# A change to a kernel

A Trainium2 kernel in Tile for eight cores. Each change is traced through the code before it is run; then its result is given, and at the end why.

## The inputs

From the reference program:

~~~python
D_MODEL = 1024
BATCH = 1
SEQ = 256
DEPTH = 2
CHUNK = 64
N_MIXERS = 2
DA_HEADS = 8
DA_HEAD_DIM = 64
DA_V_DIM = 2 * DA_HEAD_DIM
DA_PROJ = 3 * DA_HEADS * 2 * DA_HEAD_DIM
Q_BLOCK = 128
GLA_HEADS = 4
GLA_KEY_WIDTH = D_MODEL // 2
GLA_VAL_WIDTH = D_MODEL
GLA_DK = GLA_KEY_WIDTH // GLA_HEADS
GLA_DV = GLA_VAL_WIDTH // GLA_HEADS
GLA_PROJ = 2 * GLA_KEY_WIDTH + 2 * GLA_VAL_WIDTH
GLA_GATE_RANK = 16
GLA_TAU = 16.0
FFN_DIM = 2816
N_EXPERTS = 8
TOP_K = 2
EXPERT_DIM = 3584
EXPERT_BLOCK = 256
NORM_EPS = 1e-6
kernel_name = "hybrid_diffattn_gla_moe_adaln_encoder"
_drawn_inputs = setup_float32
def setup_float32(seed: int = 0) -> dict:
    key = jax.random.key(0)
    ks = iter(jax.random.split(key, 40))
    n_a = (DEPTH + 1) // 2
    n_b = DEPTH // 2
    D = D_MODEL
    def nrm(shape, scale):
        return jax.random.normal(next(ks), shape, jnp.float32) * scale
    def gain(shape):
        return 1.0 + nrm(shape, 0.05)
    return {
        "x": nrm((BATCH, SEQ, D), 1.0),
        "c": nrm((BATCH, D), 1.0),
        "ada_w": nrm((DEPTH, D, 6 * D), D ** -0.5),
        "ada_b": nrm((DEPTH, 6 * D), 0.02),
        "norm1_g": gain((DEPTH, D)),
        "norm2_g": gain((DEPTH, D)),
        "da_w_in": nrm((n_a, D, DA_PROJ), D ** -0.5),
        "da_q_gain": gain((n_a, 2, DA_HEAD_DIM)),
        "da_k_gain": gain((n_a, 2, DA_HEAD_DIM)),
        "da_lam_q1": nrm((n_a, DA_HEAD_DIM), 0.1),
        "da_lam_k1": nrm((n_a, DA_HEAD_DIM), 0.1),
        "da_lam_q2": nrm((n_a, DA_HEAD_DIM), 0.1),
        "da_lam_k2": nrm((n_a, DA_HEAD_DIM), 0.1),
        "da_subln_g": gain((n_a, DA_V_DIM)),
        "da_w_out": nrm((n_a, DA_HEADS * DA_V_DIM, D), (DA_HEADS * DA_V_DIM) ** -0.5),
        "gla_w_in": nrm((n_b, D, GLA_PROJ), D ** -0.5),
        "gla_w_a1": nrm((n_b, D, GLA_GATE_RANK), D ** -0.5),
        "gla_w_a2": nrm((n_b, GLA_GATE_RANK, GLA_KEY_WIDTH), GLA_GATE_RANK ** -0.5),
        "gla_b_a": nrm((n_b, GLA_KEY_WIDTH), 0.1),
        "gla_out_g": gain((n_b, GLA_DV)),
        "gla_w_out": nrm((n_b, GLA_VAL_WIDTH, D), GLA_VAL_WIDTH ** -0.5),
        "ffn_w1": nrm((n_a, D, FFN_DIM), D ** -0.5),
        "ffn_w3": nrm((n_a, D, FFN_DIM), D ** -0.5),
        "ffn_w2": nrm((n_a, FFN_DIM, D), FFN_DIM ** -0.5),
        "moe_router": nrm((n_b, D, N_EXPERTS), D ** -0.5),
        "moe_w1": nrm((n_b, N_EXPERTS, D, EXPERT_DIM), D ** -0.5),
        "moe_w3": nrm((n_b, N_EXPERTS, D, EXPERT_DIM), D ** -0.5),
        "moe_w2": nrm((n_b, N_EXPERTS, EXPERT_DIM, D), EXPERT_DIM ** -0.5),
    }
def setup_float32(seed=0):
    import zlib
    import numpy as np
    out = dict(_drawn_inputs(seed))
    spreads = {}
    factors = {'da_k_gain': 3.006, 'da_lam_q1': 6.995, 'da_lam_k1': 8.0}
    for name, (base, spread) in spreads.items():
        noise = np.random.default_rng([zlib.crc32(name.encode()), seed]).standard_normal(out[name].shape)
        drawn = base * np.exp(spread * noise) if base else spread * noise
        out[name] = __import__('jax').numpy.asarray(drawn.astype(out[name].dtype))
    for name, factor in factors.items():
        out[name] = (out[name] * factor).astype(out[name].dtype)
    return out
def setup_inputs():
    return {k: jnp.asarray(v).astype(jnp.bfloat16) for k, v in setup_float32(0).items()}
~~~

## The kernel

This version passes the check below. Parts that the changes do not touch are left out, as marked.

~~~python
import contextlib
import numpy as np
import ml_dtypes
import concourse.bass as bass
from concourse import mybir
from concourse.dve_ops import TENSOR_ADD_SAT, TENSOR_MUL_SAT
BF = mybir.dt.bfloat16
F32 = mybir.dt.float32
I32 = mybir.dt.int32
U32 = mybir.dt.uint32
ACT = mybir.ActivationFunctionType
ALU = mybir.AluOpType
AX = mybir.AxisListType
EPS = 1e-6
FMAX = float(np.finfo(np.float32).max)
ALL = ("core_a", "core_b", "hbm")
def input_shard_spec():
    return {
        "ada_w": (None, None, ALL),
        "ada_b": (None, ALL),
        "da_w_out": (None, None, ALL),
        "gla_w_a2": (None, None, ("core_a", "core_b")),
# ... lines 23 to 29 left out
def _core_table():
    tab = np.zeros((8, 81), np.float32)
    for c in range(8):
        h = c // 4
        tab[c, 0:8] = np.eye(8)[c]
        tab[c, 8:16] = np.arange(8) ^ h
        e = np.arange(8) ^ h
        tab[c, 80] = -2.0 ** (-8.0 * (c + 1) / 8)
        tab[c, 16:80] = (e[None, :] < e[:, None]).astype(np.float32).reshape(64)
    return tab
def kernel(tc, ins, outs):
    nc = tc.nc
    V, S, T, G = nc.vector, nc.scalar, nc.tensor, nc.gpsimd
    ET = mybir.EngineType
    groups = [list(range(8))]
    core_d = nc.inline_tensor(_core_table(), "core_tab")
    def rsqrt_big(out, in_):
        S.activation(out, in_, ACT.Ln, bias=epsc[0:out.shape[0], :])
        S.activation(out, out, ACT.Exp, scale=-0.5)
    def rsqrt(out, in_):
        rsqrt_big(out, in_)
    def sync_dep(a, b):
        tc.add_manual_dep(
            a.ins, b.ins.name,
            mybir.DependencyInfo(mybir.DependencyClass.Sync, mybir.DependencyReason.DATA),
            reason="pace")
    with contextlib.ExitStack() as es:
        cp = es.enter_context(tc.sbuf_pool(name="const", bufs=1))
# ... lines 58 to 60 left out
        def wa(shape):
            return wpa.tile(shape, BF, name="wa", tag="wa")
        def wb(shape):
            return wpb.tile(shape, BF, name="wb", tag="wb")
        recv01 = rp.tile([128, 2, 2048], BF, name="recv01")
        recv2 = rp.tile([128, 8, 256], BF, name="recv2")
        recv = [recv01[:, 0, :].rearrange("p (r f) -> p r f", r=8),
                recv01[:, 1, :].rearrange("p (r f) -> p r f", r=8), recv2[:]]
        rmod = [rp.tile([128, 8, 6], F32, name=f"rmod{i}") for i in range(2)]
        rst_ = [rp.tile([128, 8, 2], F32, name=f"rst{i}") for i in range(2)]
        rmisc = rp.tile([128, 8, 26], F32, name="rmisc")
# ... lines 72 to 76 left out
        def bcast(out, in_, pat="R p f -> S p R f"):
            sem = next(semi)
            inc = cc.remote_dma_broadcast_einops(out, in_, remote_sem=sem, repeat=pat, sizes={"b": 8} if "b" in pat else None)
            cc.wait_inc(sem, inc, acquire=[out])
        def a2a(out, in_):
            sem = next(semi)
            inc = cc.remote_dma_broadcast_einops(out, in_, remote_sem=sem, rearrange="R p S f -> S p R f")
            cc.wait_inc(sem, inc, acquire=[out])
        es.enter_context(tc.manual_schedule(engines={ET.PE, ET.Activation, ET.DVE, ET.Pool, ET.SP}))
        es2 = contextlib.ExitStack()
        wk = es2.enter_context(tc.sbuf_pool(name="work", bufs=1))
        pp = es2.enter_context(tc.psum_pool(name="ps", bufs=8))
        def ps(shape, dt=F32):
            return pp.tile(shape, dt, name="p", tag="p")
        def warm(n, alloc=None):
            w = (alloc or ps)([128, 512])
            for _ in range(n):
                T.matmul(w[:], idb, cst[:, 0:512], start=True, stop=True)
        hist = []
        pace = [1900.0]
        def load(out, in_, run=1024):
            i = nc.sync.dma_start(out=out, in_=in_)
            size = 2
            for d in out.shape:
                size *= d
            t_, j = 0.0, len(hist) - 1
            while j >= 0 and t_ < pace[0]:
                t_ += hist[j][1]
                j -= 1
            if j >= 0:
                sync_dep(i, hist[j][0])
            hist.append((i, size / 335.0 * (1.0 if run >= 512 else 2.0)))
        def gate(op, i):
            if i < len(hist):
                sync_dep(hist[i][0], op)
        S.preload_act_table_set("natural_log_exp_and_others")
        pid = nc.sync.partition_id()
        vpid = V.partition_id()
        vpar = vpid % 2
        vofs = [vpar * 128, 128 - vpar * 128]
        crow = cp.tile([8, 128], BF, name="crow")
        nc.sync.dma_start(out=crow[:], in_=ins["c"][0].rearrange("(k p) -> k p", p=128))
        cst = cp.tile([128, 1024], BF, name="cst")
        xt = wk.tile([128, 2, 1024], BF, name="xt", tag="t4b")
        idb, gmaskt, tri, bd64 = (cst[:, i * 128:i * 128 + 128] for i in range(4))
        rstm, iota1 = cst[:, 512:768], cst[:, 768:1024]
        rows = cp.tile([128, 128], BF, name="rows")
        G.memset(rows[:], 0.0)
        G.memset(idb, 1.0)
        G.affine_select(idb, idb, [[1, 128]], ALU.is_equal, 0.0, base=0, channel_multiplier=-1)
        S.dma_start(out=rows[8:24, :], in_=ins["norm1_g"].rearrange("l (k p) -> (l k) p", p=128))
        S.dma_start(out=rows[24:40, :], in_=ins["norm2_g"].rearrange("l (k p) -> (l k) p", p=128))
        S.dma_start(out=rows[40:52, :], in_=ins["ada_b"].rearrange("l (k p) -> (l k) p", p=128))
        G.dma_start(out=rows[52:53, :], in_=ins["da_q_gain"].rearrange("a m d -> a (m d)"))
        G.dma_start(out=rows[53:54, :], in_=ins["da_k_gain"].rearrange("a m d -> a (m d)"))
        G.dma_start(out=rows[54:55, :], in_=ins["da_subln_g"][:, :])
        G.dma_start(out=rows[56:57, :], in_=ins["gla_b_a"][:, :])
        G.memset(cst[:, 128:384], 1.0)
        G.affine_select(gmaskt, gmaskt, [[1, 128]], ALU.is_ge, 0.0, base=0, channel_multiplier=-1)
        G.memset(gmaskt[0:64, 64:128], 0.0)
        G.affine_select(tri, tri, [[1, 128]], ALU.is_gt, 0.0, base=0, channel_multiplier=-1)
        G.memset(bd64, 0.0)
        for o in (0, 64):
            G.memset(bd64[o:o + 64, o:o + 64], 1.0 / 64)
        G.memset(rstm, 1.0)
        G.memset(cst[:, 512:768:64], 0.0)
        G.iota(iota1, [[1, 256]], base=1, channel_multiplier=0, allow_small_or_imprecise_dtypes=True)
        bias = cp.tile([128, 2, 256], BF, name="bias")
        dneg = wk.tile([128, 2, 256], BF, name="dneg")
        G.iota(bias[:], [[128, 2], [-1, 256]], base=0, channel_multiplier=1, allow_small_or_imprecise_dtypes=True)
        G.iota(dneg[:], [[-128, 2], [1, 256]], base=0, channel_multiplier=-1, allow_small_or_imprecise_dtypes=True)
        adab_v = [ins["ada_w"][l].rearrange("(k p) n -> p k n", p=128) for l in range(2)]
        ada_t = []
        def ada(layer):
            a, b = wa([128, 8, 512]), wb([128, 8, 256])
            for k in range(0, 8, 2):
                load(a[:, k:k + 2, :], adab_v[layer][:, k:k + 2, 0:512])
                load(b[:, k:k + 2, :], adab_v[layer][:, k:k + 2, 512:768])
            ada_t.append((a, b))
        for b in range(2):
            load(xt[:, b, :], ins["x"][0][b * 128:b * 128 + 128, :])
        ada(0)
        outg = cp.tile([128, 1], BF, name="outg")
        nc.sync.dma_start(out=outg[:], in_=ins["gla_out_g"][0, bass.ds((pid % 2) * 128, 128)].rearrange("(p a) -> p a", a=1))
        core = cp.tile([128, 81], F32, name="core")
        nc.sync.dma_start(out=core[:], in_=core_d[bass.ds(pid, 1), :].broadcast_to([128, 81]))
        oneh, iota8p, ordm = core[:, 0:8], core[:, 8:16], core[:, 16:80].rearrange("p (a b) -> p a b", a=8)
        lamt = cp.tile([128, 4, 64], BF, name="lamt")
        for i, nm in enumerate(["da_lam_q1", "da_lam_k1", "da_lam_q2", "da_lam_k2"]):
            G.dma_start(out=lamt[:, i, :], in_=ins[nm][0:1, :].broadcast_to([128, 64]))
        daw = ins["da_w_in"][0].rearrange("(k p) (j n) -> p k j n", p=128, j=3)
        wqkv = wb([128, 8, 3, 128])
        for j in range(3):
            load(wqkv[:, :, j, :], daw[:, :, j, bass.ds(pid * 128, 128)], 256)
        xown = wk.tile([128, 2, 128], BF, name="xown")
        f1, f3 = wb([128, 8, 384]), wb([128, 8, 384])
        for t_, nm in ((f1, "ffn_w1"), (f3, "ffn_w3")):
            G.memset(t_[:, :, 352:384], 0.0)
        f2 = wb([128, 3, 1024])
        G.memset(f2[96:128, 2, :], 0.0)
        wog = wb([128, 3, 8, 128])
        wdo, gr, wgo = wog[:, 0], wog[:, 1], wog[:, 2]
        load(wdo, ins["da_w_out"][0].rearrange("(p k) n -> p k n", p=128))
        ada(1)
        for t_, nm in ((f1, "ffn_w1"), (f3, "ffn_w3")):
            for k in (0, 2, 4, 6):
                load(t_[:, k:k + 2, 0:352], ins[nm][0].rearrange("(k p) n -> p k n", p=128)[:, k:k + 2, :])
        for k in range(2):
            load(f2[:, k, :], ins["ffn_w2"][0][k * 128:k * 128 + 128, :])
        load(f2[0:96, 2, :], ins["ffn_w2"][0][256:352, :])
        gw = ins["gla_w_in"][0].rearrange("(k p) n -> p k n", p=128)
        hd = pid // 2
        par = pid % 2
        gq = wa([128, 8, 512])
        wa1 = cp.tile([128, 8, 16], BF, name="wa1")
        load(wa1[:], ins["gla_w_a1"][0].rearrange("(k p) n -> p k n", p=128), 32)
        wa2 = cp.tile([16, 128], BF, name="wa2")
        load(wa2[:], ins["gla_w_a2"][0])
        for o in (0, 512):
            for k in (0, 4):
                load(gq[:, k:k + 4, o // 4:o // 4 + 128], gw[:, k:k + 4, bass.ds(hd * 128 + o, 128)], 256)
        for k in (0, 2, 4, 6):
            load(gq[:, k:k + 2, 256:512], gw[:, k:k + 2, bass.ds(hd * 256 + 1024, 256)])
        for k in (0, 4):
            load(gr[:, k:k + 4, :], gw[:, k:k + 4, bass.ds(pid * 128 + 2048, 128)], 256)
        load(wgo, ins["gla_w_out"][0].rearrange("(p k) n -> p k n", p=128))
        wr = cp.tile([128, 8], BF, name="wr")
        load(wr[:], ins["moe_router"][0])
        h4 = pid // 4
        c4 = pid % 4
        mw1 = ins["moe_w1"][0].rearrange("e (k p) n -> p (e k) n", p=128)
        mw3 = ins["moe_w3"][0].rearrange("e (k p) n -> p (e k) n", p=128)
        mw2 = ins["moe_w2"][0].rearrange("e h d -> (e h) d")
        nbk = [4 if p % 2 == 0 else 3 for p in range(8)]
        mw = [[None] * 3 for _ in range(8)]
        def moe_load(p, q):
            nb = nbk[p]
            e = p + h4 if p % 2 == 0 else p - h4
            col = c4 * 512 if nb == 4 else c4 * 384 + 2048
            if q < 2:
                t_ = wa([128, 8, 512]) if nb == 4 else wb([128, 8, 384])
                src = (mw1, mw3)[q]
                for k in range(0, 8, 2):
                    load(t_[:, k:k + 2, :], src[:, bass.ds(e * 8 + k, 2), bass.ds(col, nb * 128)])
            else:
                t_ = wa([128, 4, 1024]) if nb == 4 else wb([128, 3, 1024])
                if p == 7:
                    for c0, c1 in ((0, 512), (512, 768), (768, 1024)):
                        load(t_[:, :, c0:c1], ins["moe_w2"][0].rearrange("e (a h) d -> h (e a) d", h=128)[
                            :, bass.ds(e * 28 + c4 * 3 + 16, 3), c0:c1])
                for k in range(nb if p != 7 else 0):
                    load(t_[:, k, :], mw2[bass.ds(e * 3584 + col + k * 128, 128), :])
            mw[p][q] = t_
        for p, q in [(0, 0), (0, 1), (0, 2), (1, 0), (1, 1), (1, 2), (2, 0), (2, 1), (2, 2), (3, 0), (4, 0), (4, 1),
                     (3, 1), (3, 2), (5, 0), (4, 2), (5, 1),
                     (6, 0), (6, 1), (5, 2), (6, 2), (7, 0), (7, 1), (7, 2)]:
            moe_load(p, q)
        epsc = cp.tile([128, 1], F32, name="epsc")
        V.memset(epsc[:], EPS)
        lnsc = cp.tile([128, 1], F32, name="lnsc")
        V.memset(lnsc[:], float(-0.5 * np.log(128.0)))
        on256 = cp.tile([128, 128], BF, name="on256")
        V.memset(on256[:], 1.0 / 256)
        ones = cp.tile([128, 128], BF, name="ones")
        V.memset(ones[:], 1.0)
        onk = cp.tile([128, 1], BF, name="onk")
        V.memset(onk[:], 1.0 / 1024)
        onf = cp.tile([128, 1], F32, name="onf")
        V.memset(onf[:], 1.0)
        qz = wk.tile([128, 2, 256], BF, name="qz")
        V.memset(qz[:], 0.0)
        kdv = wk.tile([128, 4, 128], BF, name="kdv")
        V.memset(kdv[:], 0.0)
        pc = ps([128, 8], BF)
        T.transpose(pc[:], crow[:], idb[0:8, 0:8])
        ce = cp.tile([128, 8], F32, name="ce")
        S.activation(ce[:], pc[:], ACT.Exp, scale=-1.0)
        V.tensor_scalar(ce[:], ce[:], 1.0, None, ALU.add)
        V.reciprocal(ce[:], ce[:])
        V.tensor_mul(ce[:], pc[:], ce[:])
        chl = cp.tile([128, 8, 2], BF, name="chl")
        V.tensor_copy(chl[:, :, 0], ce[:])
        V.tensor_sub(chl[:, :, 1], ce[:], chl[:, :, 0])
        V.tensor_tensor(bias[:], bias[:], dneg[:], ALU.max)
        pr = ps([128, 128], BF)
        T.transpose(pr[:], rows[:], idb)
        vec = cp.tile([128, 64], F32, name="vec")
        V.tensor_copy(vec[:], pr[:, 0:64])
        adab = [vec[:, 40:46], vec[:, 46:52]]
        ssq = cp.tile([128, 2], F32, name="ssq")
        junk = wk.tile([128, 1024], BF, name="junk")
        for b in range(2):
            S.activation(junk[:], xt[:, b, :], ACT.Square, scale=1.0 / 32, accum_out=ssq[:, b:b + 1])
        rsqrt(ssq[:], ssq[:])
        def mods_mm(layer):
            a, b = ada_t[layer]
            pm = ps([128, 6, 2])
            for k in range(8):
                for i in range(6):
                    w = a[:, k, i * 128:i * 128 + 128] if i < 4 else b[:, k, (i - 4) * 128:(i - 3) * 128]
                    T.matmul(pm[:, i, :], w, chl[:, k, :], start=k == 0 and i == 0, stop=k == 7 and i == 5)
            m = cp.tile([128, 6], F32, name=f"mod{layer}")
            V.tensor_add(m[:], pm[:, :, 0], adab[layer])
            gate(V.tensor_add(m[:], pm[:, :, 1], m[:]), (12, 999)[layer])
            bcast(rmod[layer][:], m[:])
        nown = cp.tile([128, 4], F32, name="nown")
        def own6(src, out, n, nm):
            t_ = cp.tile([128, n, 8], F32, name=nm)
            V.tensor_tensor(t_[:], src.rearrange("p (j r) -> p j r", r=8), oneh[:, None, :].to_broadcast([128, n, 8]), ALU.mult)
            V.reduce_sum(out, t_[:], axis=AX.X)
        def gscale(layer, which):
            al = rmod[layer][:].rearrange("p r f -> p (r f)")
            g = cp.tile([128, 8], F32, name=f"gs{which}_{layer}")
            o = 8 if which == 1 else 32
            nv = vec[:, 8 + (which - 1) * 16 + layer * 8:16 + (which - 1) * 16 + layer * 8]
            V.scalar_tensor_tensor(g[:], al[:, o:o + 8], 1.0, nv, ALU.add, ALU.mult)
            return g
        def mods_own(layer):
            al = rmod[layer][:].rearrange("p r f -> p (r f)")
            o = cp.tile([128, 6], F32, name=f"own{layer}")
            own6(al, o[:], 6, f"ownt{layer}")
            g = cp.tile([128, 2], F32, name=f"owng{layer}")
            V.scalar_tensor_tensor(g[:, 0:1], o[:, 1:2], 1.0, nown[:, layer:layer + 1], ALU.add, ALU.mult)
            V.scalar_tensor_tensor(g[:, 1:2], o[:, 4:5], 1.0, nown[:, 2 + layer:3 + layer], ALU.add, ALU.mult)
            return o, g
        xn = wk.tile([128, 2, 1024], BF, name="xn", tag="t4")
        for b in range(2):
            V.tensor_scalar(xn[:, b, :], xt[:, b, :], ssq[:, b:b + 1], None, ALU.mult)
        V.tensor_copy(xown[:], xt[:, :, bass.ds(vpid * 128, 128)])
        idf = cp.tile([128, 128], F32, name="idf")
        V.tensor_copy(idf[:], idb)
        pt = []
        for k0, n in ((0, 4), (4, 1), (5, 3)):
            t_ = ps([128, n, 256], BF)
            for kk in range(n):
                for b in range(2):
                    T.transpose(t_[:, kk, b * 128:b * 128 + 128], xn[:, b, (k0 + kk) * 128:(k0 + kk) * 128 + 128], idb)
                pt.append(t_[:, kk, :])
        gq8 = cp.tile([128, 1], F32, name="gq8")
        V.tensor_scalar(gq8[:], vec[:, 52:53], 0.125, None, ALU.mult)
        sub8 = cp.tile([128, 1], F32, name="sub8")
        V.tensor_scalar(sub8[:], vec[:, 54:55], 0.8, None, ALU.mult)
        lp = cp.tile([128, 2, 64], F32, name="lp")
        lv = lamt[:].rearrange("p (a b) d -> p a b d", a=2)
        V.tensor_mul(lp[:], lv[:, :, 0, :], lv[:, :, 1, :])
        ls = cp.tile([128, 2], F32, name="ls")
        V.reduce_sum(ls[:], lp[:], axis=AX.X)
        S.activation(ls[:], ls[:], ACT.Exp)
        nlam = cp.tile([128, 1], F32, name="nlam")
        V.tensor_sub(nlam[:], ls[:, 1:2], ls[:, 0:1])
        V.tensor_scalar(nlam[:], nlam[:], -0.2, None, ALU.add)
        mods_mm(0)
        G.tensor_scalar(bias[:], bias[:], core[:, 80:81], None, ALU.mult)
        G.memset(bias[0:64, 0, 64:256], -1e30)
        G.memset(bias[64:128, 0, 128:256], -1e30)
        G.memset(bias[0:64, 1, 192:256], -1e30)
        wz = ps([128, 512])
        for _ in range(4):
            T.matmul(wz[:], idb, xt[:, 0, 0:512], start=True, stop=True)
        al0 = rmod[0][:].rearrange("p r f -> p (r f)")
        g10 = gscale(0, 1)
        hT = wk.tile([128, 8, 256], BF, name="hT", tag="t4b")
        ko = (0, 5, 1, 6, 2, 3, 7, 4)
        for k in ko:
            if k < 5:
                V.tensor_scalar(hT[:, k, :], pt[k], g10[:, k:k + 1], al0[:, k:k + 1], ALU.mult, ALU.add)
            else:
                S.activation(hT[:, k, :], pt[k], ACT.Identity, scale=g10[:, k:k + 1], bias=al0[:, k:k + 1])
        own6(vec[:, 8:40], nown[:], 4, "nownt")
        outgf = cp.tile([128, 1], F32, name="outgf")
        V.tensor_copy(outgf[:], outg[:])
        qp, kp = ps([128, 256]), ps([128, 256])
        for dst, j in ((qp, 0), (kp, 1)):
            for k in ko:
                T.matmul(dst[:], wqkv[:, k, j, :], hT[:, k, :], start=k == 0, stop=k == 4)
        pss = [ps([128, 256]) for _ in range(2)]
        sqb = wk.tile([128, 2, 256], BF, name="sqb")
        rqk = wk.tile([128, 2, 256], F32, name="rqk")
        vp = ps([128, 2, 128])
        sqk = wk.tile([128, 256], BF, name="sqk")
        S.activation(sqb[:, 0, :], qp[:], ACT.Square)
        for b in range(2):
            for k in range(8):
                T.matmul(vp[:, b, :], hT[:, k, b * 128:b * 128 + 128], wqkv[:, k, 2, :], start=k == 0, stop=k == 7)
            if b == 0:
                T.matmul(pss[0][:], bd64, sqb[:, 0, :], start=True, stop=True)
                S.activation(sqk[:], kp[:], ACT.Square)
                rsqrt_big(rqk[:, 0, :], pss[0][:])
        T.matmul(pss[1][:], bd64, sqk[:], start=True, stop=True)
        kT = wk.tile([128, 256], BF, name="kT")
        for m in range(2):
            sl = slice(64 * m, 64 * m + 64)
            V.scalar_tensor_tensor(qz[sl, m, :], qp[sl, :], gq8[sl, :], rqk[sl, 0, :], ALU.mult, ALU.mult)
        rsqrt_big(rqk[:, 1, :], pss[1][:])
        V.scalar_tensor_tensor(kT[:], kp[:], vec[:, 53:54], rqk[:, 1, :], ALU.mult, ALU.mult)
        vt = wk.tile([128, 2, 128], BF, name="vt")
        V.tensor_copy(vt[:], vp[:])
        sps = []
        for b in (1, 0):
            nk = 128 * (b + 1)
            sp = ps([128, 2, 256])
            T.matmul(sp[:, :, 0:nk], idb, bias[:, b, None, 0:nk].to_broadcast([128, 2, nk]), start=True, stop=False)
            for m in range(2):
                T.matmul(sp[:, m, 0:nk], qz[:, m, b * 128:b * 128 + 128], kT[:, 0:nk], start=False, stop=m == 1)
            sps.append((b, nk, sp))
        mx = wk.tile([128, 2, 2], F32, name="mx")
        ll = wk.tile([128, 2, 2], F32, name="ll")
        Eall = wk.tile([128, 2, 2, 256], F32, name="Eall", tag="t4")
        Eb = [Eall[:, b, :, :] for b in range(2)]
        for b, nk, sp in sps:
            V.tensor_reduce(mx[:, b, :], sp[:, :, 0:nk], axis=AX.X, op=ALU.max, negate=True)
            for m in (1, 0):
                S.activation(Eb[b][:, m, 0:nk], sp[:, m, 0:nk], ACT.Exp, bias=mx[:, b, m:m + 1], accum_out=ll[:, b, m:m + 1])
        PT = [wk.tile([128, b + 1, 128], BF, name=f"PT{b}") for b in range(2)]
        on = wk.tile([128, 2, 128], BF, name="on")
        oss = wk.tile([128, 2], F32, name="oss")
        pos_ = []
        for b, nk, sp in sps:
            E = Eb[b]
            V.reciprocal(ll[:, b, 1:2], ll[:, b, 1:2])
            Pb = wk.tile([128, nk], BF, name=f"Pb{b}")
            V.tensor_scalar(E[:, 1, 0:nk], E[:, 1, 0:nk], ll[:, b, 1:2], nlam[:], ALU.mult, ALU.mult)
            V.reciprocal(ll[:, b, 0:1], ll[:, b, 0:1])
            V.scalar_tensor_tensor(Pb[:], E[:, 0, 0:nk], ll[:, b, 0:1], E[:, 1, 0:nk], ALU.mult, ALU.add)
            pT = ps([128, b + 1, 128], BF)
            for kb in range(b + 1):
                T.transpose(pT[:, kb, :], Pb[:, kb * 128:kb * 128 + 128], idb)
            if b:
                S.copy(PT[b][:], pT[:])
            else:
                V.tensor_copy(PT[b][:], pT[:])
            po = ps([128, 128])
            for kb in range(b + 1):
                T.matmul(po[:], PT[b][:, kb, :], vt[:, kb, :], start=kb == 0, stop=kb == b)
            pos_.append((b, po))
            S.activation(junk[:, b * 128:b * 128 + 128], po[:], ACT.Square, scale=128.0 ** -0.5, accum_out=oss[:, b:b + 1])
        for b, po in pos_:
            rsqrt(oss[:, b:b + 1], oss[:, b:b + 1])
            V.tensor_scalar(on[:, b, :], po[:], oss[:, b:b + 1], None, ALU.mult)
        oTp = ps([128, 256], BF)
        for b in range(2):
            T.transpose(oTp[:, b * 128:b * 128 + 128], on[:, b, :], idb)
        snd = [wk.tile([128, 256], BF, name=f"snd{i}") for i in range(2)]
        gate(V.tensor_scalar(snd[0][:], oTp[:], sub8[:], None, ALU.mult), 31)
        bcast(recv[0], snd[0][:], "R (a b) f -> S (R a) b f")
        mods_mm(1)
        xo_p = ps([128, 256], BF)
        for b in range(2):
            T.transpose(xo_p[:, b * 128:b * 128 + 128], xown[:, b, :], idb)
        xTo = cp.tile([128, 256], F32, name="xTo")
        V.tensor_copy(xTo[:], xo_p[:])
        ow0, og0 = mods_own(0)
        sh20 = cp.tile([128, 8], BF, name="sh20")
        V.tensor_copy(sh20[:], al0[:, 24:32])
        warm(3)
        def pre_x(gate_, gsc, res, nm):
            gg = cp.tile([128, 1], F32, name=nm + "gg")
            V.tensor_mul(gg[:], gate_, gsc)
            rg = wk.tile([128, 256], F32, name=nm + "rg", tag={"x1": "geb", "x2": "gB"}[nm])
            V.tensor_scalar(rg[:], res[:], gsc, None, ALU.mult)
            return gg, rg
        def outproj(w, rv):
            yp = ps([128, 256])
            for h in range(8):
                T.matmul(yp[:], w[:, h, :], rv[:, h, :], start=h == 0, stop=h == 7)
            return yp
        def send_x(yp, gate_, res, pre, sb, rv, strv, i, nm):
            gg, rg = pre
            V.scalar_tensor_tensor(sb[:], yp[:], gg[:], rg[:], ALU.mult, ALU.add)
            bcast(rv, sb[:])
            xo = cp.tile([128, 256], F32, name=nm)
            V.scalar_tensor_tensor(xo[:], yp[:], gate_, res[:], ALU.mult, ALU.add)
            sq = wk.tile([128, 256], BF, name=f"ssend{i}")
            S.activation(sq[:], xo[:], ACT.Square)
            pst = ps([128, 2])
            for b in range(2):
                T.matmul(pst[:, b:b + 1], sq[:, b * 128:b * 128 + 128], onk[:], start=True, stop=True)
            so = wk.tile([128, 2], F32, name=f"stsend{i}")
            gate(V.tensor_copy(so[:], pst[:]), (37, 58)[i])
            bcast(strv[:], so[:])
            return xo
        def recv_stats(strv, i):
            r = cp.tile([128, 2], F32, name=f"rt{i}")
            V.reduce_sum(r[:], strv[:].rearrange("p r f -> p f r"), axis=AX.X)
            rsqrt(r[:], r[:])
            return r
        def rbcast(r, i):
            pb = ps([128, 256])
            for b in range(2):
                T.matmul(pb[:, b * 128:b * 128 + 128], r[:, b:b + 1].to_broadcast([128, 128]), idf[:], start=True, stop=True)
            rb = wk.tile([128, 256], F32, name=f"rb{i}", tag="rb")
            S.copy(rb[:], pb[:])
            return rb
        pre1 = pre_x(ow0[:, 2:3], og0[:, 1:2], xTo, "x1")
        x1T = send_x(outproj(wdo, recv[0]), ow0[:, 2:3], xTo, pre1, snd[1], recv[1], rst_[0], 0, "x1T")
        fbp = ps([128, 6])
        for j in range(3):
            for q, w in enumerate((f1, f3)):
                for k in range(8):
                    T.matmul(fbp[:, j * 2 + q:j * 2 + q + 1], w[:, k, j * 128:j * 128 + 128], sh20[:, k:k + 1], start=k == 0, stop=k == 7)
        fb = cp.tile([128, 6], F32, name="fb")
        V.tensor_copy(fb[:], fbp[:])
        ow1, og1 = mods_own(1)
        al1 = rmod[1][:].rearrange("p r f -> p (r f)")
        sh11 = cp.tile([128, 8], BF, name="sh11")
        V.tensor_copy(sh11[:], al1[:, 0:8])
        pre2 = pre_x(ow0[:, 5:6], og1[:, 0:1], x1T, "x2")
        rt1 = recv_stats(rst_[0], 1)
        uT = wk.tile([128, 3, 256], BF, name="uT")
        ups = []
        for j in range(3):
            up = ps([128, 2, 256])
            for q, w in enumerate((f1, f3)):
                for k in range(8):
                    T.matmul(up[:, q, :], w[:, k, j * 128:j * 128 + 128], recv[1][:, k, :], start=k == 0, stop=k == 7)
            if j == 0:
                rb1 = rbcast(rt1, 1)
                S.preload_act_table_set("silu_and_others")
            ups.append(up)
        for j in range(3):
            up = ups[j]
            t1 = wk.tile([128, 256], F32, name=f"ft1_{j}", tag=f"f{j}")
            t3 = wk.tile([128, 256], F32, name=f"ft3_{j}", tag=f"f{3 + j}")
            V.tensor_tensor(t1[:], up[:, 0, :], rb1[:], ALU.mult)
            S.activation(t1[:], t1[:], ACT.Silu, bias=fb[:, 2 * j:2 * j + 1])
            V.tensor_tensor(t3[:], up[:, 1, :], rb1[:], ALU.mult)
            V.scalar_tensor_tensor(uT[:, j, :], t3[:], fb[:, 2 * j + 1:2 * j + 2], t1[:], ALU.add, ALU.mult)
        a2s = wk.tile([128, 8, 256], BF, name="a2s", tag="t4")
        yps = [ps([128, 2, 256]) for _ in range(4)]
        for j in range(3):
            for s in range(8):
                T.matmul(yps[s // 2][:, s % 2, :], f2[:, j, s * 128:s * 128 + 128], uT[:, j, :],
                         start=j == 0 and s % 2 == 0, stop=j == 2 and s % 2 == 1)
        for s2 in range(4):
            if s2 % 2:
                last = S.copy(a2s[:, s2 * 2:s2 * 2 + 2, :], yps[s2][:])
            else:
                V.tensor_copy(a2s[:, s2 * 2:s2 * 2 + 2, :], yps[s2][:])
# ... lines 515 to 523 left out
        gb = cp.tile([128, 4], F32, name="gb")
# ... lines 525 to 528 left out
        a1c = cp.tile([16, 1], BF, name="a1c")
        V.tensor_copy(a1c[:], pa[:])
        T.matmul(pb[:, 3:4], wa2[:], a1c[:], start=True, stop=True)
        V.tensor_add(gb[:, 3:4], pb[:, 3:4], vec[:, 56:57])
        nbr = cp.tile([128, 1], F32, name="nbr")
        V.tensor_scalar(nbr[:], gb[:, 2:3], -1.0, None, ALU.mult)
# ... lines 535 to 537 left out
        bv = cp.tile([128, 256], F32, name="bv")
        V.tensor_copy(bv[:], bvp[:])
        warm(1)
        def fold(rv):
            zp = ps([128, 256])
            for r in range(8):
                T.matmul(zp[:], idb, rv[:, r, :], start=r == 0, stop=r == 7)
            return zp
        zp = fold(recv[2])
# ... lines 547 to 550 left out
        x2t = cp.tile([128, 2, 128], F32, name="x2t")
        V.tensor_copy(x2t[:], x2p[:])
        rowp = ps([128, 3, 128])
        for i, a in enumerate((ow1[:, 2:3], ow1[:, 5:6], og1[:, 1:2])):
            T.matmul(rowp[:, i, :], a.to_broadcast([128, 128]), idf[:], start=True, stop=True)
        rowt = cp.tile([128, 3, 128], F32, name="rowt")
        V.tensor_copy(rowt[:], rowp[:])
# ... lines 558 to 564 left out
        a1 = wk.tile([16, 256], BF, name="a1")
        V.tensor_copy(a1[:], a1p[:])
        rb2 = rbcast(rt2, 2)
        zp = ps([128, 256])
        T.matmul(zp[:], wa2[:], a1[:], start=True, stop=True)
        qp = ps([128, 2, 256])
        for k in range(8):
# ... lines 572 to 583 left out
        gl = lambda nm, dt=F32, tag=None: wk.tile([128, 256], dt, name=nm, tag=tag or nm)
        t, t0, t1 = gl("gz", tag="f0"), gl("g0", tag="f1"), gl("g1", tag="f2")
        V.tensor_tensor(t[:], zp[:], rb2[:], ALU.mult)
        S.activation(t0[:], t[:], ACT.Abs, bias=gb[:, 3:4])
        S.activation(t0[:], t0[:], ACT.Exp, scale=-1.0)
        S.activation(t0[:], t0[:], ACT.Ln, bias=1.0)
        V.tensor_scalar(t1[:], t[:], gb[:, 3:4], 0.0, ALU.add, ALU.min)
        tk, tq, tr = gl("tk", tag="f3"), gl("tq", tag="f4"), gl("tr", tag="f5")
# ... lines 592 to 594 left out
        B = gl("gB")
        V.tensor_tensor_scan(B[:], rstm, t1[:], 0.0, ALU.mult, ALU.add)
        eb, enb = gl("geb"), gl("genb")
        S.activation(enb[:], B[:], ACT.Exp, scale=-1.0 / 16)
        S.activation(eb[:], B[:], ACT.Exp, scale=1.0 / 16, bias=lnsc[:])
        Bl = B[:].rearrange("p (n c) -> p n c", n=4)[:, :, 63]
        dl = wk.tile([128, 8], F32, name="dl")
# ... lines 602 to 608 left out
        gvt = wk.tile([128, 2, 256], BF, name="gvt")
        def vhalf(b):
            for j, o in enumerate(vofs):
                V.scalar_tensor_tensor(gvt[:, b, j * 128:j * 128 + 128], vps[b][:, bass.ds(o, 128)], rt2[:, b:b + 1],
                                       bv[:, bass.ds(o, 128)], ALU.mult, ALU.add)
        vhalf(0)
        qd, ki = gl("qd", BF), gl("ki", BF)
# ... lines 616 to 624 left out
        for v_ in range(4):
            T.transpose(kdp[:, v_, :], kdv[:, v_, :], idb)
        ap_ = ps([128, 2, 128])
        for b in range(2):
            T.matmul(ap_[:, b, :], ki[:, b * 128:b * 128 + 128], qd[:, b * 128:b * 128 + 128], start=True, stop=True)
        vhalf(1)
        kds = wk.tile([128, 4, 128], BF, name="kds")
        S.copy(kds[:], kdp[:])
        am = wk.tile([128, 2, 128], BF, name="am")
# ... lines 634 to 636 left out
        kv01, kv2 = ps([128, 2, 256]), ps([128, 256])
        T.matmul(kv01[:, 0, :], kds[:, 0, :], gvt[:, 0, :], start=True, stop=True)
        T.matmul(kv01[:, 1, :], kds[:, 1, :], gvt[:, 0, :], start=True, stop=True)
        T.matmul(kv2[:], kds[:, 2, :], gvt[:, 0, :], start=True, stop=False)
        T.matmul(kv2[:], kds[:, 3, :], gvt[:, 1, :], start=False, stop=True)
        stb = wk.tile([128, 2, 256], BF, name="stb")
        stb2 = wk.tile([128, 256], BF, name="stb2")
        S.copy(stb[:, 0:2, :], kv01[:])
        V.tensor_copy(stb2[:], kv2[:])
        S.activation(er[:], tr[:], ACT.Exp, scale=-1.0, bias=nbr[:])
        op = ps([128, 2, 256])
        for vb in range(2):
            vs = slice(vb * 128, vb * 128 + 128)
            for b in range(2):
                T.matmul(op[:, vb, b * 128:b * 128 + 128], gvt[:, b, vs], am[:, b, :], start=True, stop=False)
                for n in (2 * b, 2 * b + 1):
                    if n > 0:
                        T.matmul(op[:, vb, n * 64:n * 64 + 64], stb[:, n - 1, vs] if n < 3 else stb2[:, vs], qd[:, n * 64:n * 64 + 64], start=False, stop=(n % 2 == 1))
        S.activation(sqb[:], op[:], ACT.Square)
        S.activation(er[:], er[:], ACT.Ln, bias=1.0)
        S.activation(er[:], er[:], ACT.Exp, scale=-1.0)
        V.scalar_tensor_tensor(er[:], tr[:], gb[:, 2:3], er[:], ALU.add, ALU.mult)
# ... lines 659 to 667 left out
        g1s = cp.tile([128, 128], F32, name="g1s")
        V.tensor_tensor(g1s[:], g1r, gsr, ALU.mult)
        x2g = wk.tile([128, 2, 128], F32, name="x2g")
        V.tensor_tensor(x2g[:], x2t[:], gsr[:, None, :].to_broadcast([128, 2, 128]), ALU.mult)
        wrs = cp.tile([128, 16], F32, name="wrs")
# ... lines 673 to 675 left out
        x3T = cp.tile([128, 256], F32, name="x3T")
# ... lines 677 to 679 left out
        lpz = ps([128, 26])
        T.matmul(lpz[:, 18:26], onf[:].to_broadcast([128, 128]), wrs[:, 8:16], start=True, stop=True)
        xtp = ps([128, 2, 128])
        for b in range(2):
            T.matmul(lpz[:, b * 9:b * 9 + 8], x3T[:, b * 128:b * 128 + 128], wrs[:, 0:8], start=True, stop=True)
        for b in range(2):
            T.matmul(lpz[:, b * 9 + 8:b * 9 + 9], sq3[:, b * 128:b * 128 + 128], onk[:], start=True, stop=True)
        for b in range(2):
            for h in range(8):
                T.matmul(xtp[:, b, :], recv[1][:, h, b * 128:b * 128 + 128], wgo[:, h, :], start=h == 0, stop=h == 7)
        warm(9)
        lpo = cp.tile([128, 26], F32, name="lpo")
        gate(S.copy(lpo[:], lpz[:]), 86)
        bcast(rmisc[:], lpo[:])
        x3t = cp.tile([128, 2, 128], F32, name="x3t")
        xg = wk.tile([128, 2, 128], BF, name="xg")
        x3g = wk.tile([128, 2, 128], F32, name="x3g")
# ... lines 697 to 707 left out
        def ups_(shape, dt=F32):
            return pu.tile(shape, dt, name="u", tag="u")
        def big(shape, dt=F32):
            return pb_.tile(shape, dt, name="b", tag="b")
        sm = lambda shape, nm, dt=F32: mk.tile(shape, dt, name=nm)
# ... lines 713 to 732 left out
        MM = sm([128, 2, 2, 8], "MM")
        V.tensor_tensor(MM[:], iota8p[:, None, None, :].to_broadcast([128, 2, 2, 8]),
                        ix[:, :, 0:2].rearrange("p b i -> p i b")[:, :, :, None].to_broadcast([128, 2, 2, 8]), ALU.is_equal)
        M = [MM[:, i] for i in range(2)]
        msk = sm([128, 2, 8], "msk", BF)
        V.tensor_add(msk[:], M[0], M[1])
        rk = ups_([128, 3, 8])
        T.matmul(rk[:, 0, :], tri, msk[:, 0, :], start=True, stop=True)
        T.matmul(rk[:, 1, :], ones[:], msk[:, 0, :], start=True, stop=False)
        T.matmul(rk[:, 1, :], tri, msk[:, 1, :], start=False, stop=True)
        T.matmul(rk[:, 2, :], ones[:], msk[:, 0, :], start=True, stop=False)
        T.matmul(rk[:, 2, :], ones[:], msk[:, 1, :], start=False, stop=True)
        tabi = sm([128, 24], "tabi", I32)
        V.tensor_scalar(tabi[:, 16:24], rk[:, 2, :], 40.0, None, ALU.max)
# ... lines 747 to 751 left out
        def mksel(p, eng):
            for b in range(2):
                eng.tensor_scalar(sel[p % 4][:, b, :], iota1, rkm[:, b, p:p + 1], rt[:, b:b + 1], ALU.is_equal, ALU.mult)
# ... lines 755 to 762 left out
        def offsets():
            V.tensor_tensor(om[:], ordm, cnt[:, None, :].to_broadcast([128, 8, 8]), ALU.mult)
            V.tensor_scalar(nz[:], cnt[:], 1.0, None, ALU.min)
            V.tensor_scalar(tabi[:, 0:8], cnt[:], 1.0, None, ALU.max)
            V.reduce_sum(off[:], om[:], axis=AX.X)
            V.scalar_tensor_tensor(stp[:], off[:], 128.0, nz[:], ALU.add, ALU.mult)
            V.tensor_scalar(tabi[:, 8:16], stp[:], 128.0, None, ALU.add)
# ... lines 770 to 786 left out
        def loads(cols, et, hi):
            _, vals = nc.values_load_multi_w_load_instructions(
                tabi[0:1, cols:cols + 8], engines=[et], min_val=1, max_val=hi, skip_runtime_bounds_check_because=why)
            return vals
# ... lines 791 to 816 left out
        def gat(p, q):
# ... lines 818 to 823 left out
            for kk in range(2):
                k = q * 2 + kk
                dst = hsel[p % 2][q // 2][:, k % 4, :]
                if q >= 2:
                    S.activation(dst.shape_from_register(sn["a"][p]), g[:, kk, :].shape_from_register(sn["a"][p]),
                                 ACT.Identity, bias=al1[:, 24 + k:25 + k])
                else:
                    V.custom_op(TENSOR_ADD_SAT, out=dst.shape_from_register(sn["v"][p]),
# ... lines 832 to 846 left out
        def yb(p, i):
            y = big([128, 2, 256])
            nb = nbk[p]
            for j in range(nb):
                for dd in range(2):
                    d = i * 2 + dd
                    T.matmul(y[:, dd, :].shape_from_register(sn["p"][p]), mw[p][2][:, j, d * 128:d * 128 + 128],
                             us[p % 2][:, j, :].shape_from_register(sn["p"][p]),
                             start=j == 0 and dd == 0, stop=j == nb - 1 and dd == 1)
            yev(p, i, y)
        def yev(p, i, y):
            dst = sndm[:, i * 2:i * 2 + 2, :].rearrange("p a (c n) -> p a c n", c=3)
            src = y[:, :, None, :].to_broadcast([128, 2, 3, 256])
            if i % 2:
                S.activation(dst.shape_from_register(sy["a"][p][1]), src.shape_from_register(sy["a"][p][0]), ACT.Copy)
            else:
                V.tensor_copy(dst.shape_from_register(sy["v"][p][1]), src.shape_from_register(sy["v"][p][0]))
# ... lines 864 to 867 left out
        def comb_map():
            G.tensor_scalar(posm[:], pos[:], 256.0, None, ALU.subtract)
            for b in range(2):
                for hf, pp_ in ((0, pos), (1, posm)):
                    dst = sg2[:, b, hf * 256:hf * 256 + 256]
                    G.tensor_scalar(tg[:], iota1, pp_[:, b, 0:1], gt[:, b, 0:1], ALU.is_equal, ALU.mult)
                    G.tensor_scalar(dst, iota1, pp_[:, b, 1:2], gt[:, b, 1:2], ALU.is_equal, ALU.mult)
                    G.tensor_tensor(dst, dst, tg[:], ALU.add)
        def comb_tr():
            cpt = ups_([128, 4, 256], BF)
            for s in range(4):
                for b in range(2):
                    T.transpose(cpt[:, s, b * 128:b * 128 + 128], sg2[:, b, s * 128:s * 128 + 128], idb)
            V.tensor_copy(ct[:], cpt[:])
        warm(3, ups_)
# ... lines 883 to 945 left out
        for s in range(4):
            ysp = big([128, 128])
            for r in range(8):
                T.matmul(ysp[:], rA[:, r, s * 128:s * 128 + 128], idb, start=r == 0, stop=r == 7)
            V.tensor_tensor(ysb[:, s, :], ysp[:], g2r, ALU.mult)
            for t in ((), (0, 1), (2,), (3,))[s]:
# ... lines 952 to 960 left out
~~~

## The check

Each version is built for the chip and then run in the instruction-level simulator with its race detector on. The run must end, and the outputs must be finite and agree with the reference within bounds. A version can fail by a data race, a semaphore race, a deadlock, NaN or inf, wrong values, a read of memory that it has not written, or a refusal by the build. The simulator fills memory that was never written with NaN and refuses most reads of bytes that still belong to an earlier tile. Tile gives a tile its slot at its first write; tiles of one tag take their slots in the order in which the code first writes them, while other ready work may be reordered; a deadlock over slots is found when the kernel is built.

## Change 1, to the kernel above

~~~diff
--- before.py
+++ after.py
@@ -167,7 +167,8 @@
         daw = ins["da_w_in"][0].rearrange("(k p) (j n) -> p k j n", p=128, j=3)
         wqkv = wb([128, 8, 3, 128])
         for j in range(3):
-            load(wqkv[:, :, j, :], daw[:, :, j, bass.ds(pid * 128, 128)], 256)
+            for k in (0, 4):
+                load(wqkv[:, k:k + 4, j, :], daw[:, k:k + 4, j, bass.ds(pid * 128, 128)], 256)
         xown = wk.tile([128, 2, 128], BF, name="xown")
         f1, f3 = wb([128, 8, 384]), wb([128, 8, 384])
         for t_, nm in ((f1, "ffn_w1"), (f3, "ffn_w3")):
@@ -258,23 +259,25 @@
         V.tensor_copy(chl[:, :, 0], ce[:])
         V.tensor_sub(chl[:, :, 1], ce[:], chl[:, :, 0])
         V.tensor_tensor(bias[:], bias[:], dneg[:], ALU.max)
-        pr = ps([128, 128], BF)
-        T.transpose(pr[:], rows[:], idb)
-        vec = cp.tile([128, 64], F32, name="vec")
-        V.tensor_copy(vec[:], pr[:, 0:64])
-        adab = [vec[:, 40:46], vec[:, 46:52]]
         ssq = cp.tile([128, 2], F32, name="ssq")
         junk = wk.tile([128, 1024], BF, name="junk")
         for b in range(2):
             S.activation(junk[:], xt[:, b, :], ACT.Square, scale=1.0 / 32, accum_out=ssq[:, b:b + 1])
         rsqrt(ssq[:], ssq[:])
-        def mods_mm(layer):
+        wz = ps([128, 512])
+        def hot(n):
+            for _ in range(n):
+                T.matmul(wz[:], idb, xt[:, 0, 0:512], start=True, stop=True)
+        pms = [ps([128, 6, 2]), None]
+        def mods_k(layer, ks):
             a, b = ada_t[layer]
-            pm = ps([128, 6, 2])
-            for k in range(8):
+            pm = pms[layer]
+            for k in ks:
                 for i in range(6):
                     w = a[:, k, i * 128:i * 128 + 128] if i < 4 else b[:, k, (i - 4) * 128:(i - 3) * 128]
                     T.matmul(pm[:, i, :], w, chl[:, k, :], start=k == 0 and i == 0, stop=k == 7 and i == 5)
+        def mods_out(layer):
+            pm = pms[layer]
             m = cp.tile([128, 6], F32, name=f"mod{layer}")
             V.tensor_add(m[:], pm[:, :, 0], adab[layer])
             gate(V.tensor_add(m[:], pm[:, :, 1], m[:]), (12, 999)[layer])
@@ -299,10 +302,18 @@
             V.scalar_tensor_tensor(g[:, 0:1], o[:, 1:2], 1.0, nown[:, layer:layer + 1], ALU.add, ALU.mult)
             V.scalar_tensor_tensor(g[:, 1:2], o[:, 4:5], 1.0, nown[:, 2 + layer:3 + layer], ALU.add, ALU.mult)
             return o, g
+        hot(4)
+        mods_k(0, (0, 1))
+        hot(2)
+        pr = ps([128, 128], BF)
+        T.transpose(pr[:], rows[:], idb)
+        vec = cp.tile([128, 64], F32, name="vec")
+        V.tensor_copy(vec[:], pr[:, 0:64])
+        adab = [vec[:, 40:46], vec[:, 46:52]]
+        mods_k(0, (2, 3))
         xn = wk.tile([128, 2, 1024], BF, name="xn", tag="t4")
         for b in range(2):
             V.tensor_scalar(xn[:, b, :], xt[:, b, :], ssq[:, b:b + 1], None, ALU.mult)
-        V.tensor_copy(xown[:], xt[:, :, bass.ds(vpid * 128, 128)])
         idf = cp.tile([128, 128], F32, name="idf")
         V.tensor_copy(idf[:], idb)
         pt = []
@@ -312,6 +323,15 @@
                 for b in range(2):
                     T.transpose(t_[:, kk, b * 128:b * 128 + 128], xn[:, b, (k0 + kk) * 128:(k0 + kk) * 128 + 128], idb)
                 pt.append(t_[:, kk, :])
+        mods_k(0, (4, 5))
+        hot(2)
+        mods_k(0, (6, 7))
+        mods_out(0)
+        G.tensor_scalar(bias[:], bias[:], core[:, 80:81], None, ALU.mult)
+        G.memset(bias[0:64, 0, 64:256], -1e30)
+        G.memset(bias[64:128, 0, 128:256], -1e30)
+        G.memset(bias[0:64, 1, 192:256], -1e30)
+        hot(5)
         gq8 = cp.tile([128, 1], F32, name="gq8")
         V.tensor_scalar(gq8[:], vec[:, 52:53], 0.125, None, ALU.mult)
         sub8 = cp.tile([128, 1], F32, name="sub8")
@@ -325,14 +345,6 @@
         nlam = cp.tile([128, 1], F32, name="nlam")
         V.tensor_sub(nlam[:], ls[:, 1:2], ls[:, 0:1])
         V.tensor_scalar(nlam[:], nlam[:], -0.2, None, ALU.add)
-        mods_mm(0)
-        G.tensor_scalar(bias[:], bias[:], core[:, 80:81], None, ALU.mult)
-        G.memset(bias[0:64, 0, 64:256], -1e30)
-        G.memset(bias[64:128, 0, 128:256], -1e30)
-        G.memset(bias[0:64, 1, 192:256], -1e30)
-        wz = ps([128, 512])
-        for _ in range(4):
-            T.matmul(wz[:], idb, xt[:, 0, 0:512], start=True, stop=True)
         al0 = rmod[0][:].rearrange("p r f -> p (r f)")
         g10 = gscale(0, 1)
         hT = wk.tile([128, 8, 256], BF, name="hT", tag="t4b")
@@ -342,6 +354,7 @@
                 V.tensor_scalar(hT[:, k, :], pt[k], g10[:, k:k + 1], al0[:, k:k + 1], ALU.mult, ALU.add)
             else:
                 S.activation(hT[:, k, :], pt[k], ACT.Identity, scale=g10[:, k:k + 1], bias=al0[:, k:k + 1])
+        V.tensor_copy(xown[:], xt[:, :, bass.ds(vpid * 128, 128)])
         own6(vec[:, 8:40], nown[:], 4, "nownt")
         outgf = cp.tile([128, 1], F32, name="outgf")
         V.tensor_copy(outgf[:], outg[:])
@@ -419,7 +432,9 @@
         snd = [wk.tile([128, 256], BF, name=f"snd{i}") for i in range(2)]
         gate(V.tensor_scalar(snd[0][:], oTp[:], sub8[:], None, ALU.mult), 31)
         bcast(recv[0], snd[0][:], "R (a b) f -> S (R a) b f")
-        mods_mm(1)
+        pms[1] = ps([128, 6, 2])
+        mods_k(1, range(8))
+        mods_out(1)
         xo_p = ps([128, 256], BF)
         for b in range(2):
             T.transpose(xo_p[:, b * 128:b * 128 + 128], xown[:, b, :], idb)
~~~

### Trace

1. The hunks in order:
   - `wqkv` loads: three `load` calls become six, same tile and same bytes, so every later `hist` index rises by 3.
   - `pr`, `vec` and `adab` leave their early place. `wz` is created early, with `hot(n)` writing its bank. `mods_mm` splits into `mods_k` (PE), writing the tile in `pms`, and `mods_out` (DVE, broadcast).
   - After `mods_own`: `hot(4)`, `mods_k(0,(0,1))`, `hot(2)`, `pr`/`vec`/`adab`, `mods_k(0,(2,3))`. The `xown` copy leaves this place.
   - After the `pt` transposes: the rest of `mods_k(0)`, `mods_out(0)`, the Pool work on `bias`, `hot(5)`.
   - The old `mods_mm(0)`, Pool block and `wz` block go.
   - After the `hT` loop: `V.tensor_copy(xown[:], xt[:, :, bass.ds(vpid * 128, 128)])`. It touches `xt` and `xown`, while `hT` carries tag "t4b".
   - Layer 1: `pms[1]`, `mods_k(1, range(8))`, `mods_out(1)`.

2. `wqkv` loads. For j=0..2 and k in (0, 4), the slices `k:k+4` cover k=0..3 and 4..7 of both source and destination. All 8 rows of each j are written once, with matching shapes [128, 4, 128]. Coverage is complete.

3. Do the shifted `gate` indices tie a load to an operation that needs that load?
   - New indices: `xt` 0–1, ada(0) 2–9, `wqkv` 10–15, `wdo` 16, ada(1) 17–24, `f1`/`f3` 25–32, `f2` 33–35, `wa1` 36, `wa2` 37, `gq` 38–45, `gr` 46–47, `wgo` 48, `wr` 49, and expert loads from 50.
   - Gate 12 holds load 12 (`wqkv` j=1, k=0) until the layer-0 `m` add. That add needs loads 2–9, `chl` and `vec`. Nothing before it on DVE reads `wqkv`.
   - Gate 31 holds the seventh `f1`/`f3` load until `snd[0]`. `snd[0]` needs loads 10–15 and is followed, not preceded, by the ada(1) consumers (17–24).
   - Gate 37 holds `wa2` until the first `so`. Work before it uses `wdo` (16) and ada(1), and `f1` is first read in `fbp`, issued after `send_x`.
   - Gate 58 is the first load of (0,2), and 86 the second of (3,0): (0,0) is 50–53, (0,1) 54–57, (0,2) 58–61, (1,*) 62–72, (2,*) 73–84, (3,0) 85–88. The printed work up to each gate uses no expert weights; the second `send_x` call is left out.
   - No printed cycle comes from the gates.

4. `mods_k` accumulation. `pm` is [128, 6, 2] fp32, 48 bytes in one bank.
   - First trip k=0, i=0 has start=True and clears the written bits of its bank. k=0, i=1..5 then find clear bits and overwrite. k=1..7 add, and k=7, i=5 carries stop.
   - Does `hot(2)`, with its own start=True between k=1 and k=2, clear those bits? The Trainium skill's PSUM page limits the clear to the bank holding the output. `wz` is [128, 512] fp32, a full 2 KiB bank of its own, so the partial sums survive. The transposes of `rows` and `xn` write other tiles as well.

5. PSUM slots, tag "p", 8 buffers. First writes run `pc`, `wz`, `pms[0]`, `pr`, three `pt` tiles (7 so far), `qp` (8), then `kp` (9th).
   - `pc` is last read by the `ce` multiply, long before `kp`, so a slot is back.
   - Next come `pss[0]`, `vp` and `pss[1]`, whose first writes start with `vp`. By then `wz` has ended at `hot(5)`, `pms[0]` at `mods_out(0)`, `pr` at `vec`, and the `pt` tiles at the `hT` writes. Each ends earlier in code order than the write that needs its slot.
   - `pms[1]` is created at its own use, one tile as before.

6. New names. `adab` is read inside `mods_out`; it is assigned after `pr`, before `mods_out(0)`. `pms[1]` is None until assigned just before `mods_k(1, …)`. `vec` is written before `gq8`, `gscale` and `own6` read it. `idb`, `xt` and `chl` are written before `hot` and `mods_k` read them. On Pool, `core` is loaded by SP ahead of the gated loads. The operands are those already used on their engines.

7. The moved `xown` copy. Lines:
   - `xt = wk.tile([128, 2, 1024], BF, name="xt", tag="t4b")`
   - `hT = wk.tile([128, 8, 256], BF, name="hT", tag="t4b")`
   - `wk = es2.enter_context(tc.sbuf_pool(name="work", bufs=1))`

   Each tile is 4096 bytes per partition, and the tag has one slot. `hT` therefore takes the very bytes of `xt`, and may do so only once every accessor of `xt` has finished.

8. Accessors of `xt`: its two loads, the `ssq` squares on ScalarE, the `hot` matmuls on PE, the `xn` scalings on DVE, and the `xown` copy on DVE. Is each ahead of the first `hT` write?
   - Squares: yes, needed by `ssq` and then `xn`.
   - `xn`: yes, needed by the transposes.
   - `hot(5)`, the last PE reader: issued before the `hT` loop and waiting on nothing from `hT`, so it finishes.
   - `xown`: the loop `for k in ko` starts at k=0, which takes the `V.tensor_scalar(hT[:, k, :], …)` branch. DVE's stream is now `hT` k=0, 1, 2, 3, 4 and then `xown`.

9. Following k=0. The first write of `hT` needs the single t4b slot. That slot is freed when `xt` is released, and the release depends on the `xown` copy. The copy sits after five `hT` writes on the same engine. ScalarE's share (k=5, 6, 7) does not help, since it also writes `hT`.

10. Could the copy be hoisted? It needs only `xt`, so a free scheduler could place it early. The kernel, however, enters `tc.manual_schedule(engines={ET.PE, ET.Activation, ET.DVE, ET.Pool, ET.SP})`, which names DVE, so its order is read here as the code's order. The Trainium skill describes VectorE's queue as strict FIFO, so the engine cannot move the copy ahead either. Before the change the copy stood right after the `xn` scalings, ahead of `hT`, and the cycle did not exist.

11. Could the outcome instead be stale data in `xown`? That would require `hT` to be given the slot while `xt` still has a reader pending. The release waits on all accessors, so the slot is not handed over, and the wait closes on itself instead of producing a wrong read.

12. Weighing. The load split, gates, PSUM banks and new names hold. The one fault is the moved read of `xt`: `hT` waits for the slot of `xt`, and the last reader of `xt` waits behind `hT` on DVE. It does not depend on timing, and a slot cycle of this kind is met at build, before any value is computed. The remaining doubt is whether the builder may still lift the copy over the blocked write. The forecast is a deadlock.

Verdict before the run: it deadlocks (chance of passing: 7 in 100).

### Result

The version deadlocked.

~~~text
concourse.bass_interp.DeadlockException: Deadlock detected!
Tile hT_498 (needed by I-500, InstActivation from kernel.py::356) is waiting for a slot of tag 't4b' of pool 'work' (bufs=1); all of that tag's slots are held by xt_132.
If the tiles on a line above must be live at the same time, raise bufs= for their tag or give some of them another tag.
Core 0, ins I-211, InstDMACopy from kernel.py::98 deadlocked waiting for instruction I-623, InstTensorScalarPtr from kernel.py::433 to complete in instruction I-211
Core 0, ins I-212, InstDMACopy from kernel.py::98 deadlocked waiting for instruction I-211, InstDMACopy from kernel.py::98 to start in instruction I-212
Core 0, ins I-213, InstDMACopy from kernel.py::98 deadlocked waiting for instruction I-212, InstDMACopy from kernel.py::98 to start in instruction I-213
Core 0, ins I-220, InstDMACopy from kernel.py::98 deadlocked waiting for instruction I-722, InstTensorCopy from kernel.py::470 to complete in instruction I-220
Core 0, ins I-220, InstDMACopy from kernel.py::98 deadlocked waiting for instruction I-212, InstDMACopy from kernels/tile
~~~

## Trying a fix

Steps 7 to 10 already found this fault: hT_498, first written by I-500 on ScalarE, waits for the only t4b slot, held by xt_132, whose xown copy follows hT writes on VectorE. I-211 and I-220 are gated loads queued behind; the message is cut in I-220. That copy must precede the hT loop.

~~~diff
--- before.py
+++ after.py
@@ -346,4 +346,5 @@
         V.tensor_sub(nlam[:], ls[:, 1:2], ls[:, 0:1])
         V.tensor_scalar(nlam[:], nlam[:], -0.2, None, ALU.add)
+        V.tensor_copy(xown[:], xt[:, :, bass.ds(vpid * 128, 128)])
         al0 = rmod[0][:].rearrange("p r f -> p (r f)")
         g10 = gscale(0, 1)
@@ -355,5 +356,4 @@
             else:
                 S.activation(hT[:, k, :], pt[k], ACT.Identity, scale=g10[:, k:k + 1], bias=al0[:, k:k + 1])
-        V.tensor_copy(xown[:], xt[:, :, bass.ds(vpid * 128, 128)])
         own6(vec[:, 8:40], nown[:], 4, "nownt")
         outgf = cp.tile([128, 1], F32, name="outgf")
~~~

The xown copy now stands on VectorE after nlam and before gscale, so every reader of xt precedes the first hT write and waits on nothing from hT. It still follows mods_out(0), off the path to the first broadcast. No tile or count is added. The remaining risk is a second fault hidden by the first, in the shifted gates or in the PSUM slots; the printed order shows none, so a pass is likely. Chance of passing: 89 in 100.

The patched version passed the check.

The run confirms that ordering the `xown` copy before the `hT` loop removes the cycle, and that no second fault was hidden; it was not run on a chip. The patch cures the fault and gives up only the copy's place behind the `hT` writes. The place right after the `xn` scalings would serve too. "first written by I-500 on ScalarE" is false: the message says "needed by", and the first `hT` write in the code is k=0 on VectorE.

## Why change 1 failed

The deciding rule comes from the code: with one slot for the tag and a fixed order on VectorE, the last VectorE read of `xt` has to precede every VectorE write of `hT`. The message confirms that the slot was never handed over. Before the change, the copy's place right after the `xn` scalings protected these lines.

On a chip. The build stops while the instructions are being ordered, so no program exists and nothing reaches a chip.

The trace in hindsight. Steps 7 to 9 decided it and hold. The result settles the doubt in steps 10 and 12 whether the builder would lift the copy over the blocked write; it did not. Step 10 rested on a reading of `manual_schedule`, and step 3 on a `send_x` call that is left out. The patched version keeps the split loads, the shifted gates, the PSUM order and the new names, and its pass supports steps 2 to 6.

To carry over. When a read of a tile is moved later in a manually ordered kernel, look for the later tile that takes its slot (with `bufs=1`, the next tile of the same tag), and check that the moved read waits for no write of that tile, neither through its engine's order nor through its data.
